# A change to a kernel

A Trainium2 kernel in raw Bass. Each change is traced through the code before it is run; then its result is given, and at the end why.

## The inputs

From the reference program:

~~~python
D_MODEL = 1024
BATCH = 1
SEQ = 256
DEPTH = 1
CHUNK = 64
Q_BLOCK = 128
TOKEN_BLOCK = 128
EPS = 1e-6
SB_HEADS = 8
SB_HEAD_DIM = 64
SB_WIDTH = SB_HEADS * SB_HEAD_DIM
MLA_HEADS = 8
MLA_NOPE_DIM = 64
MLA_ROPE_DIM = 32
MLA_QK_DIM = MLA_NOPE_DIM + MLA_ROPE_DIM
MLA_V_DIM = 64
MLA_Q_RANK = 384
MLA_KV_RANK = 256
MLA_WIDTH = MLA_HEADS * MLA_V_DIM
ROPE_THETA = 10000.0
MIX_WIDTH = SB_WIDTH + MLA_WIDTH
IN_SPLITS = (SB_WIDTH, 2 * SB_WIDTH, 3 * SB_WIDTH,
             3 * SB_WIDTH + MLA_Q_RANK,
             3 * SB_WIDTH + MLA_Q_RANK + MLA_KV_RANK)
IN_PROJ_WIDTH = 3 * SB_WIDTH + MLA_Q_RANK + MLA_KV_RANK + MLA_ROPE_DIM
PEER_HEADS = 8
PEER_N_KEYS = 128
PEER_N_EXPERTS = PEER_N_KEYS * PEER_N_KEYS
PEER_KEY_DIM = 256
PEER_HALF_DIM = PEER_KEY_DIM // 2
PEER_TOPK = 16
DEPTH_2 = 2
GRID_W = 64
CTX_LEN = 256
FOURIER_WIDTH = D_MODEL // 4
FOURIER_GROUPS = 4
FOURIER_GROUP_DIM = FOURIER_WIDTH // FOURIER_GROUPS
DIFF_WIDTH = D_MODEL - FOURIER_WIDTH
def setup_inputs(seed=0):
    out = dict(first_inputs(seed))
    for name, value in second_inputs(seed + 1).items():
        if name != "x":
            out[name + "_2"] = value
    return out
def setup_inputs(seed=0):
    import zlib
    import numpy as np
    out = dict(_drawn_inputs(seed))
    spreads = {}
    factors = {'cq_norm': 5.559,
     'ckv_norm': 3.715,
     'q_norm': 4.879,
     'k_norm': 4.94,
     'sb_out_norm': 4.996,
     'mla_out_norm': 5.003,
     'ffn_norm': 8.0,
     'peer_w_q': 4.932,
     'peer_sub_keys': 4.917,
     'peer_u': 5.431,
     'peer_v': 4.919,
     'mix_norm_g_2': 2.792,
     'ev_lambda_q2_2': 8.0,
     'ev_lambda_k2_2': 8.0,
     'ev_subln_g_2': 25.98,
     'od_pw1_b_2': 43.292,
     'od_dw_b_2': 34.499,
     'od_ln_g_2': 91.336,
     'od_ln_b_2': 200.0,
     'od_pw2_b_2': 156.907,
     'ada_b_2': 3.474,
     'ffn_norm_g_2': 8.0,
     'ev_lambda_q1_2': 6.025,
     'ev_lambda_k1_2': 3.77}
    for name, (base, spread) in spreads.items():
        noise = np.random.default_rng([zlib.crc32(name.encode()), seed]).standard_normal(out[name].shape)
        drawn = base * np.exp(spread * noise) if base else spread * noise
        out[name] = __import__('jax').numpy.asarray(drawn.astype(out[name].dtype))
    for name, factor in factors.items():
        out[name] = (out[name] * factor).astype(out[name].dtype)
    return out
~~~

## The kernel

This version passes the check below. Parts that the changes do not touch are left out, as marked.

~~~python
from contextlib import ExitStack
import numpy as np
import concourse.bass as bass
from concourse import mybir
ALU = mybir.AluOpType
ACT = mybir.ActivationFunctionType
F32 = mybir.dt.float32
F32R = mybir.dt.float32r
I32 = mybir.dt.int32
U32 = mybir.dt.uint32
AX = mybir.AxisListType
P = 128
T = 256
# ... lines 14 to 21 left out
NKEY, TOPK, PH = 128, 16, 8
J = 128
# ... lines 24 to 28 left out
CONV = 31
# ... lines 30 to 37 left out
NB = 4
LAMBDA_INIT = 0.2
FF_PEEL, FF_UNROLL, FF_LOOPS = 3, 4, 4
GB = 4
ROUND = 12582912.0
ADA_U = 32
# ... lines 44 to 53 left out
    for layer in range(2):
# ... lines 55 to 83 left out
def plan_groups():
# ... lines 85 to 87 left out
    for i, new, one, two_, three, four in attention_rounds():
# ... lines 89 to 92 left out
        if one is not None:
            g.append(("t", one))
        if new is not None:
            g.append(("qkT", new))
        if one is not None:
            g.append(("s", one))
# ... lines 99 to 105 left out
    g += [("uw", c) for c in range(UT, J)]
    g += [("g", c) for c in range(T // GB)]
# ... lines 108 to 124 left out
TILES = plan_tiles()
GROUPS = plan_groups()
TILE_NO = {name: n for n, name in enumerate(TILES)}
GROUP_NO = {name: n for n, name in enumerate(GROUPS)}
assert len(TILE_NO) == len(TILES) and len(GROUP_NO) == len(GROUPS)
# ... lines 130 to 132 left out
def squares_before(k):
    return sum((n + 1) // 2 for n in NORM_CHUNKS[:k])
BY_POOL = ("in", "pq", "u", "ek", "ev", "eq", "ef", "pw1", "a", "b")
# ... lines 136 to 143 stand in the diff
    return sum(by_pool(t) for t in TILES[:n])
def dve_no(n):
    return split_no(n) - pool_no(n)
# ... lines 147 to 150 left out
LAST_TILE |= {("uw", c): TILE_NO["u", c] for c in range(UT, J)}
# ... lines 152 to 156 left out
LAST_TILE |= {("vs", q): TILE_NO["v", J - 1] for q in range(4)}
# ... lines 158 to 165 left out
PARAMS = [("attn_norm", 8), ("cq_norm", 3), ("ckv_norm", 2), ("sb_out_norm", 4), ("mla_out_norm", 4),
          ("ffn_norm", 8), ("ada_b", 96), ("mix_norm_g", 16), ("ffn_norm_g", 16), ("subln", 1),
          ("pw1_b", 16), ("dw_w", PE_CONV[0] * CONV), ("dw_p", len(PE_CONV) * TAPG * 4), ("dw_b", 8), ("ln_g", 8), ("ln_b", 8), ("pw2_b", 8),
          ("final_g", 8), ("cc", 16), ("lambdas", 4), ("q_norm", 96), ("k_norm", 96), ("fw", 128)]
CONSTS = [("ident", 128), ("iota", 128), ("ntri", 128), ("nones", 128),
          ("mask", ATT), ("invf", 16), ("eye32", 32)]
CONSTS2 = [("cos", T), ("sin", T), ("dc", 128), ("ds", 128), ("ct", 2 * T), ("nst", 2 * T)]
# ... lines 173 to 178 left out
def build(nc, d):
    with ExitStack() as ctx:
# ... lines 181 to 186 left out
        arena = sb("arena", [P, J * T])
# ... lines 188 to 195 left out
        fgh, fgl = (nc.alloc_sbuf_tensor_at(name, [P, 2, T], F32R, offset=arena_at + 4 * (J * T - n * 2 * T))
# ... lines 197 to 207 left out
        rT = sb("rT", [P, 4, T])
# ... lines 209 to 215 left out
        acc_all = ctx.enter_context(nc.psum_tensor("acc_all", [P, 2048], F32))
        acc = [acc_all[:, 512 * i:512 * (i + 1)] for i in range(4)]
# ... lines 218 to 222 left out
        ident, iota = con("ident"), con("iota")
        ntri, nones, mask = con("ntri"), con("nones"), con("mask")
        def cut(spec, base=0):
# ... lines 226 to 269 left out
        oneA = sq[:, 0:2 * GB * P].rearrange("p (b g n) -> p b g n", b=2, g=GB)
        oneB = sq[:, 1024:1024 + 2 * GB * P].rearrange("p (b g n) -> p b g n", b=2, g=GB)
# ... lines 272 to 357 left out
        rows_by_dve, rows_by_act, rows_by_pool = sem("rows_by_dve"), sem("rows_by_act"), sem("rows_by_pool")
        distances = sem("distances")
        ada_used = sem("ada_used")
        ada_in = [sem(f"ada_in{i}") for i in range(2)]
        c_spread = sem("c_spread")
        ada_ready = sem("ada_ready")
# ... lines 364 to 386 left out
        def used(eng, n, it=None, per=0):
            eng.wait_ge(tile_used, at(it, per, split_no, n + 1))
        def split_high(n, it=None, per=0):
            eng, q = nc.scalar, split_no(n)
            s, u = use(n, NS)
            eng.wait_ge(tile_ready[s], at(it, per, lambda m: 16 * (m // NS + 1), n))
            if q >= 2:
                eng.wait_ge(tile_used, at(it, per, split_no, n) - 1)
            nc.scalar.activation(wh[:, q % 2, :], ring[:, s, :], ACT.Copy).then_inc(high_ready, 1)
        def split_low(eng, n, it=None, per=0):
            q = split_no(n)
            eng.wait_ge(high_ready, at(it, per, split_no, n) + 1)
            if q >= 2:
                eng.wait_ge(tile_used, at(it, per, split_no, n) - 1)
            mine = low_by_pool if by_pool(TILES[n]) else low_by_dve
            eng.tensor_tensor(wl[:, q % 2, :], ring[:, n % NS, :], wh[:, q % 2, :], ALU.subtract)\
                .then_inc(mine, 1)
        def low_ready(eng, n, it=None, per=0):
# ... lines 405 to 425 left out
        def up_no(layer, f, it=None):
# ... lines 427 to 433 left out
            def do(self, ins):
                ins.then_inc(self.s, 1)
                self.n += 1
                self.eng.wait_ge(self.s, self.n)
# ... lines 438 to 448 left out
        def _(sp):
# ... lines 450 to 453 left out
            def released(n, it=None, per=0):
                kind, c = TILES[n][0:2]
                if is_split(n):
                    low_ready(sp, n, it, per)
                elif kind == "sk":
                    full(sp, ("ss", 1, 2 * c + 1))
                elif kind == "wo" and c < 4:
                    sp.wait_ge(wo_first, c + 1)
                elif kind == "wo":
                    full(sp, ("wo", c - 4))
                else:
                    full(sp, (kind, c // 2))
            def load(n, it=None, per=0):
                name = TILES[n]
# ... lines 468 to 486 left out
            def load_ada(m, it=None):
                if m >= 2:
                    sp.wait_ge(ada_used, m - 1 if it is None else it * 2 + (m - 1))
# ... lines 490 to 497 left out
            while n < len(TILES):
                kind = TILES[n][0]
# ... lines 500 to 504 left out
                if kind == "u" and TILES[n][1] == NS:
# ... lines 506 to 510 left out
                elif kind == "u" and TILES[n][1] == UT:
# ... lines 512 to 515 left out
                elif kind == "v" and TILES[n][1] == NS:
                    full(sp, ("g", T // GB - 1))
                    load_ada(ADA_U)
                    load_ada(ADA_U + 1)
                    count = J // NS - 1
                    with sp.Fori(0, count) as it:
                        load_both(n, ADA_U + 2, it)
                    n += NS * count
                elif kind == "a" and TILES[n][2] == FF_PEEL:
                    with sp.Fori(0, FF_LOOPS) as it:
                        for i in range(3 * FF_UNROLL):
                            load(n + i, it, 3 * FF_UNROLL)
                    n += 3 * FF_UNROLL * FF_LOOPS
                else:
                    load(n)
# ... lines 531 to 536 left out
        def _(pe):
# ... lines 538 to 585 left out
            def features(ps, kind, c, src, chunks=(0, 1), ready=None):
                for m in chunks:
                    w = w8(tile(kind, 2 * c + m))
# ... lines 589 to 594 left out
            def split_product(n, products, starts=(), low_first=False, it=None, per=0, turn=None, weights_move=False,
                              release=True):
                b = split_no(n) % 2
                def one(out, w, a, start=False, stop=False):
# ... lines 599 to 601 left out
                for q, (out, cols, hi, lo) in enumerate(products):
                    if turn is not None and q % 2 == 0 and q < KC:
                        pe.wait_ge(h_low, 4 * turn + q // 2 + 1)
                    one(out, wh[:, b, cols], hi, start=(q in starts))
                    if not low_first:
                        one(out, wh[:, b, cols], lo)
                low_ready(pe, n, it, per)
                for out, cols, hi, lo in products:
                    if low_first:
                        one(out, wh[:, b, cols], lo)
                    last = one(out, wl[:, b, cols], hi, stop=True)
# ... lines 613 to 619 left out
            def split_features(kind, c, groups, turn=None, chunks=(0, 1)):
                banks = [(bank(name), parts) for name, parts in groups]
                for m in chunks:
                    split_product(TILE_NO[kind, 2 * c + m],
# ... lines 624 to 626 left out
            def split_tokens(tiles, width, blocks):
                at_k, starts = 0, range(0)
                for n in tiles:
                    per = SLOT // width
                    if n == tiles[0]:
                        first = {}
                        for q, (out, bank_no, parts, tb) in enumerate(blocks):
                            first.setdefault(bank_no, q * per)
                        starts = first.values()
# ... lines 636 to 653 left out
            def spread(bank_no, last=None):
                for k in range(4):
                    last = mm(acc[bank_no][:, k * P:(k + 1) * P],
                              csil[:, 4 * (bank_no % 2) + k, bank_no // 2:bank_no // 2 + 1].broadcast_to([P, P]), ident,
                              start=True, stop=True)
                return last
            def keep_busy(n):
# ... lines 661 to 667 stand in the diff
                if c < 8:
                    split_features("in", c, [(("in", c), h_parts)], turn=0 if c == IN_ORDER[0] else None)
                else:
# ... lines 671 to 721 left out
            for i, new, one, two_, three, four in attention_rounds():
                if three is not None:
                    ps = bank(("pT", three))
                    pe.wait_ge(probs, three + 1)
                    for n in range(3):
                        last = nc.tensor.transpose(ps[:, n * P:(n + 1) * P], two["E"][:, three % 2, n * P:(n + 1) * P], ident)
# ... lines 728 to 733 stand in the diff
                    if new == 0:
                        pe.wait_ge(qk_ready, 2)
# ... lines 736 to 741 left out
                if one is not None:
                    ps = bank(("s", one))
                    drained(pe, ("qkT", one))
                    w = qkT[0:QKD, one, :]
                    mm(ps[:, 0:P], w[:, 0:P], w[:, T:T + P], start=True, stop=True)
                    fills(mm(ps[:, P:ATT], w[:, P:T], w[:, T:2 * T], start=True, stop=True), ("s", one))
                if three is not None:
# ... lines 749 to 754 left out
                    outputs(acc[1], lambda tb: sbv[:, tb, 64 * three:64 * three + 64], two["pa"][:, three % 2, :], three)\
                        .then_inc(o_done, 1)
                if four is not None:
# ... lines 758 to 760 left out
                    outputs(acc[3], lambda tb: vt[:, tb, four, :], two["PT"][:, four % 2, :], four).then_inc(mo_done, 1)
            norm(3, 4)
            norm(4, 4)
            def output_half(ps, n, k0):
                w = tile("wo", n).rearrange("p (k n) -> p k n", k=4)
                for m in range(2):
                    for k in range(4):
                        last = mm(ps[:, m * T:(m + 1) * T], w[:, k, m * P:(m + 1) * P], mixed[:, k0 + k, :],
                                  start=(k0 + m + k == 0), stop=(k0 + k == 7), skip_group_check=True)
# ... lines 770 to 830 left out
            for c in range(T // GB):
                ps = bank(("g", c))
                pe.wait_ge(rows_by_dve, c + 1)
                pe.wait_ge(rows_by_act, c + 1)
                pe.wait_ge(rows_by_pool, c + 1)
                for g in range(GB):
                    last = mm(ps[:, g * P:(g + 1) * P], oneA[:, c % 2, g, :], oneB[:, c % 2, g, :], start=True, stop=True)
# ... lines 838 to 840 left out
            def expert_out(it=None, first=False):
                for j in range(KC):
# ... lines 843 to 853 left out
                    products(hh, wh, start=first and j == 0)
# ... lines 855 to 857 left out
            expert_out(first=True)
            with pe.Fori(1, J // KC) as it:
                expert_out(it)
            for q in range(4):
# ... lines 862 to 864 left out
                for m in range(2):
                    c = 2 * q + m
                    for tb in range(TB):
# ... lines 868 to 873 stand in the diff
            split_features("ef", 0, [(("f", 0), h_parts)])
            norm(7, KC)
            def keys_of(ps, m, parts, release):
                return split_product(TILE_NO["ek", m], [(ps[:, m * T:(m + 1) * T], chunk(k), *parts(k)) for k in range(KC)],
                                     (0,) if m == 0 else (), release=release)
            k0 = bank(("k", 0))
            keys_of(k0, 0, h_parts, False)
            pe.wait_ge(late_loaded, 32)
            drained(pe, ("f", 0))
            for tb in range(TB):
                ps = bank(("fy", tb))
                for n, m in enumerate(("dc", "ds")):
# ... lines 886 to 889 left out
            fills(keys_of(k0, 1, h_parts, False), ("k", 0))
# ... lines 891 to 916 left out
            split_tokens([TILE_NO["ev", 2 + m] for m in range(4)], 512,
                         [(acc[2 * s + tb][:, :], (s, tb), parts, tb) for s, parts in enumerate((hc_parts, h_parts))
                          for tb in range(TB)])
            pe.wait_ge(rotated, 2)
            for what, i in diff_order():
# ... lines 922 to 927 left out
                elif what == "aT":
# ... lines 929 to 933 left out
                    for s in range(4):
                        last = nc.tensor.transpose(acc[i % 2][:, s * P:(s + 1) * P], E01[0][i % 3][:, s * P:(s + 1) * P], ident)
                    last.then_inc(aT_made, 1)
                elif what == "o2":
# ... lines 938 to 940 left out
                    for s in range(4):
                        last = mm(acc[2][:, 0:T], vall[:, s, i * VD:(i + 1) * VD], aT[i % 2][:, s, :],
# ... lines 943 to 1045 left out
            keep_busy(9)
# ... lines 1047 to 1053 left out
        def _(act):
            st = Steps(act, act_step)
            A = nc.scalar.activation
            def norm(k, src, n, waits, prev=None, piece_ready=None, gain=None, shift=None, first=None, first_at=0, second_at=2):
# ... lines 1058 to 1062 left out
                if shift is not None:
                    A(raw_h[:, :, T:T + 1], shift.unsqueeze(2), ACT.Copy).then_inc(shift_high, 1)
                if prev is not None:
                    full(act, prev)
                for q in range((n + 1) // 2):
                    if first is not None and q == first_at:
                        split_high(first)
                    if first is not None and q == second_at:
                        split_high(first + 1)
# ... lines 1072 to 1107 left out
            def inverse_to_bank(k):
                if k >= BY_LOGS:
                    A(psr[GROUP_NO["norm", k] % NB][:, T:2 * T], rms[:, :], ACT.Exp, scale=-0.5).then_inc(inverse_moved, 1)
                    return
                act.wait_ge(inverted, IN_BANK.index(k) + 1)
# ... lines 1113 to 1120 stand in the diff
                A(csil[:, :, :], par("cc").rearrange("p (k n) -> p k n", k=KC), ACT.Silu).then_inc(c_silu, 1)
                ps = full(act, ("lam",))
                drains(A(small[:, 2:4], ps[:, 0:2], ACT.Exp), ("lam",))
# ... lines 1124 to 1135 left out
            def highs_after(*names):
                for name in names:
                    if is_split(TILE_NO[name] + 2):
                        split_high(TILE_NO[name] + 2)
# ... lines 1140 to 1155 left out
            for c in IN_ORDER:
# ... lines 1157 to 1164 left out
                elif c < 4:
                    ins = A(sbk[:, 2 * c - 4:2 * c - 2, :], ps[:, :], ACT.Copy)
                elif c < 6:
                    ins = A(sbv[:, c - 4, :], ps[:, :], ACT.Copy)
                elif c == 6:
                    ins = A(cq[:, 0:2, :], ps[:, :], ACT.Copy)
                elif c == 7:
# ... lines 1172 to 1185 left out
                elif c == 8:
# ... lines 1187 to 1196 left out
            for i, new, one, two_, three, four in attention_rounds():
# ... lines 1198 to 1229 left out
                if three is not None and three % 2:
                    act.wait_ge(o_done, three + 1)
                    A(sbT[:, three // 2, :], acc[1][:, 0:T], ACT.Copy).then_inc(o_moved, 1)
# ... lines 1233 to 1235 left out
                if four is not None and four % 2:
                    act.wait_ge(mo_done, four + 1)
                    A(mlaT[:, four // 2, :], acc[3][:, 0:T], ACT.Copy).then_inc(mo_moved, 1)
# ... lines 1239 to 1242 left out
            norm(5, x[:, :, :], KC, [], prev=("norm", 4), piece_ready=lambda q: drained(act, ("wo", q)),
                 gain=par("ffn_norm"), first=TILE_NO["pq", 0], first_at=3, second_at=3)
# ... lines 1245 to 1256 left out
            split_high(TILE_NO["u", 0])
            split_high(TILE_NO["u", 1])
# ... lines 1259 to 1264 left out
            def activate(it):
                for i in range(NB):
                    n = t0 + 2 * i
                    b = (g0 + i) % NB
                    for m in (n + 2, n + 3):
                        split_high(m, it, 2 * NB)
                    used(act, n + 1, it, 2 * NB)
                    A(arena[:, bass.ds(it * (NB * 512) + i * 512, 512)], psr[b][:, :], ACT.Gelu).then_inc(bank_drained[b], 1)
            def gelu_pair(c, it=None):
                for n in (c, c + 1):
                    b, ub = use(GROUP_NO["uw", n], NB)
# ... lines 1276 to 1282 stand in the diff
                    if it is not None or is_split(n + 2):
                        split_high(n + 2, it, NB)
                    used(act, n, it, NB)
# ... lines 1286 to 1291 stand in the diff
                    activate(it)
                act.wait_ge(router_max, tb + 1)
                A(r_b[:, :, :], r_b[:, :, :], ACT.Exp).then_inc(router_exp, 1)
            for n in range(2):
                ps = full(act, ("rt", n))
                A(rT[:, 3, n * P:(n + 1) * P], ps[:, 2 * P:3 * P], ACT.Copy, scale=-1.0)
                drains(A(rT[:, 0:3, n * P:(n + 1) * P], ps[:, 0:3 * P].rearrange("p (q t) -> p q t", q=3), ACT.Copy),
                       ("rt", n))
            nc.scalar.preload_act_table_set("gelu_and_others")
# ... lines 1301 to 1308 stand in the diff
                    full(act, ("g", g_no - 2))
                mine = (0, GB - 1) if g_no % 2 else (GB - 1,)
                for g in mine:
                    ins = A(oneA[:, g_no % 2, g, :], iota, ACT.Abs, scale=-1.0, bias=rT[:, 0, t + g:t + g + 1])
                ins.then_inc(distances, 1)
                act.wait_ge(distances, g_no + 1)
                for g in mine:
                    row = oneA[:, g_no % 2, g, :]
                    ins = A(row, row, ACT.Relu, scale=rT[:, 3, t + g:t + g + 1], bias=rT[:, 2, t + g:t + g + 1])
                ins.then_inc(rows_by_act, 1)
# ... lines 1319 to 1325 stand in the diff
                a = j * T if it is None else it * (KC * T) + j * T
                part = arena[:, a:a + T] if it is None else arena[:, bass.ds(a, T)]
                A(hh[:, j % KC, :], part, ACT.Copy).then_inc(c_high, 1)
            for i in range(NB):
                drained(act, ("g", T // GB - 1 - i))
            c_highs(0)
            c_highs(1)
            def step(j, it=None):
                used(act, t0 + j, it, KC)
                c_highs(j + 2, it)
                split_high(t0 + j + 2, it, KC)
            with act.Fori(0, J // KC - 1) as it:
                for j in range(KC):
                    step(j, it)
            for j in range(J - KC, J - 2):
                step(j)
            used(act, TILE_NO["v", J - 1])
            for half in range(2):
                drains(A(vtok[:, half, :], full(act, ("vs", half))[:, :], ACT.Copy), ("vs", half))
            act.wait_ge(ada_ready, 1)
            logs_ready()
            norm(6, x[:, :, :], KC, [], prev=None, piece_ready=lambda q: drained(act, ("vt", q)),
                 gain=gsc[:, 1, :], shift=mod(0, 0), first=TILE_NO["eq", 0])
# ... lines 1349 to 1393 left out
            for s in range(4):
                A(vall[:, s, 0:512], acc[s][:, :], ACT.Copy).then_inc(values_in, 1)
            for what, i in diff_order():
# ... lines 1397 to 1406 left out
                elif what == "aT":
# ... lines 1408 to 1410 left out
                    A(aT[i // 2 % 2][:, :, (i % 2) * P:(i % 2 + 1) * P],
                      acc[i % 2][:, :].rearrange("p (s t) -> p s t", s=4), ACT.Copy).then_inc(aT_moved, 1)
                elif what == "o2":
                    act.wait_ge(o2_made, i + 1)
                    A(osq[:, i, :], acc[2][:, 0:T], ACT.Square)
                    A(oT[:, i, :], acc[2][:, 0:T], ACT.Copy).then_inc(o2_moved, 1)
            act.wait_ge(o_summed, H2)
            inverse_root(small[:, 20:32], small[:, 8:20], acc[3][:, 0:4 * H2:2], VD).then_inc(o_root, 1)
# ... lines 1419 to 1494 left out
            def replicas(c):
# ... lines 1496 to 1498 left out
                for b in range(4):
                    act.wait_ge(rep_made, 4 * n + b + 1)
                    A(rep[:, n % 2, b, :], acc[b][:, 0:REPW], ACT.Copy).then_inc(rep_moved, 1)
# ... lines 1502 to 1524 left out
        def _(dve):
            V = nc.vector
            st = Steps(dve, dve_step)
            TT, TS, STT = V.tensor_tensor, V.tensor_scalar, V.scalar_tensor_tensor
            def norm(k, n=D, out=None):
# ... lines 1530 to 1533 left out
                if k in IN_BANK:
                    TS(ms[:, :], ps[:, 0:T], 1.0 / n, EPS, ALU.mult, ALU.add).then_inc(mean_made, 1)
                    dve.wait_ge(root, k + 1)
                    V.reciprocal(rinv[:, :], rms[:, :]).then_inc(inverted, 1)
                    dve.wait_ge(inverted, IN_BANK.index(k) + 1)
                    return
                drains(TS(ms[:, :], ps[:, 0:T], 1.0 / n, EPS, ALU.mult, ALU.add), ("norm", k))
# ... lines 1541 to 1617 left out
            V.memset(eps, EPS).then_inc(ones_made, 1)
            V.memset(ones, 1.0).then_inc(ones_made, 1)
# ... lines 1620 to 1656 left out
            for n, (src, gname) in enumerate(((qt, "q_norm"), (kt, "k_norm"))):
# ... lines 1658 to 1669 left out
                TS(hm, hm, 1.0 / QKD, EPS, ALU.mult, ALU.add).then_inc(head_ms, 1)
# ... lines 1671 to 1682 left out
            for i, new, one, two_, three, four in attention_rounds():
                if two_ is not None:
# ... lines 1685 to 1693 left out
                    TS(e[:, P:ATT], e[:, P:ATT], sm(b, 7), None, ALU.mult).then_inc(probs, 1)
                if one is not None:
                    ps = full(dve, ("t", one))
                    drained(dve, ("z", one))
                    drains(TT(two["la"][:, one % 2, :], ps[:, 0:ATT], two["dd"][:, one % 2, :], ALU.add), ("t", one))
# ... lines 1699 to 1707 left out
                if one is not None:
# ... lines 1709 to 1713 left out
                    TS(stat[:, b, 2:4], stat[:, b, 0:2], -QKD ** -0.5, None, ALU.mult).then_inc(neg_max, 1)
# ... lines 1715 to 1735 left out
            def top16(vals, idx, rows):
                for m, r in enumerate(rows):
                    ins = V.max(vals[:, m, 0:8], r)
                st.do(ins)
                for m, r in enumerate(rows):
                    V.max_index(idx[:, m, 0:8], vals[:, m, 0:8], r)
                for m, r in enumerate(rows):
                    ins = V.match_replace(out=r, in_to_replace=vals[:, m, 0:8], in_values=r, imm_value=-3.0e38)
                st.do(ins)
                for m, r in enumerate(rows):
                    ins = V.max(vals[:, m, 8:16], r)
                st.do(ins)
                for m, r in enumerate(rows):
                    ins = V.max_index(idx[:, m, 8:16], vals[:, m, 8:16], r)
                st.do(ins)
            s_h = r_s[:, :, :].rearrange("p (h c) k -> p h c k", c=2)
            i_at = acc[1][:, 256:512]
            i_h = i_at.rearrange("p (h c k) -> p h c k", h=PH, c=2)
            steps = acc[1][:, 0:TOPK]
            st.do(V.tensor_copy(steps, iota[:, 0:TOPK]))
            for tb in range(TB):
# ... lines 1757 to 1759 left out
                st.do(V.tensor_copy(i_at, a2r["iu"].bitcast(U32)))
                first = acc[1][:, 128:256].rearrange("p (h k) -> p h k", h=PH)
                st.do(V.tensor_copy(first, s_h[:, :, 0, :]))
                st.do(TT(cand.rearrange("p h (a b) -> p h a b", a=TOPK),
                         first.unsqueeze(3).broadcast_to([P, PH, TOPK, TOPK]),
                         s_h[:, :, 1, :].unsqueeze(2).broadcast_to([P, PH, TOPK, TOPK]), ALU.add))
                top16(r_b, r_bu, [cand[:, m, :] for m in range(PH)])
                st.do(V.tensor_copy(small[:, 40:48], r_b[:, :, 0]))
                TT(r_b[:, :, :], r_b[:, :, :], small[:, 40:48].unsqueeze(2).broadcast_to([P, PH, TOPK]),
                   ALU.subtract).then_inc(router_max, 1)
                flat = a2r["bu"].bitcast(U32)
                TS(r_au[:, 0, :], flat, 4, None, ALU.logical_shift_right)
                st.do(TS(r_au[:, 1, :], flat, 15, None, ALU.bitwise_and))
                st.do(V.tensor_copy(r_ab[:, :, :], r_au[:, :, :]))
                for c in range(2):
                    st.do(TT(oh, steps.unsqueeze(1).broadcast_to([P, PH * TOPK, TOPK]),
                             r_ab[:, c, :].unsqueeze(2).broadcast_to([P, PH * TOPK, TOPK]), ALU.is_equal))
                    o4 = a2["oh"].rearrange("p (h k a) -> p h k a", h=PH, k=TOPK)
                    st.do(TT(o4, o4, i_h[:, :, c, :].unsqueeze(2).broadcast_to([P, PH, TOPK, TOPK]), ALU.mult))
                    st.do(V.tensor_reduce(r_out[:, tb, c, :], oh, AX.X, ALU.add))
                dve.wait_ge(router_exp, tb + 1)
                st.do(V.tensor_reduce(small[:, 48:56], r_b[:, :, :], AX.X, ALU.add))
                st.do(V.reciprocal(small[:, 48:56], small[:, 48:56]))
                TT(r_out[:, tb, 2, :].rearrange("p (h k) -> p h k", h=PH), r_b[:, :, :],
                   small[:, 48:56].unsqueeze(2).broadcast_to([P, PH, TOPK]), ALU.mult).then_inc(routed, 1)
            def modulation(m):
# ... lines 1786 to 1790 left out
                STT(out=w, in0=w, scalar=1.0, in1=c_rows[0], op0=ALU.mult, op1=ALU.mult,
                    accum_out=ada[:, m, 0:1]).then_inc(ada_used, 1)
            def biases():
                dve.wait_ge(ada_used, NADA)
                ada_b = par("ada_b")
                st.do(TT(ada[:, 0:2 * KC, 1], ada[:, 0:2 * KC, 1], ada_b[:, 0:2 * KC], ALU.add))
                TT(ada[:, :, 0], ada[:, :, 0], ada_b, ALU.add).then_inc(ada_ready, 1)
            def gains():
                dve.wait_ge(ada_ready, 1)
# ... lines 1800 to 1802 left out
                    st.do(STT(out=gsc[:, n, :], in0=mod(layer, part, col), scalar=1.0,
                              in1=g[:, 8 * layer:8 * layer + 8], op0=ALU.add, op1=ALU.mult))
            other = arena[:, J * T - D:J * T]
# ... lines 1806 to 1834 stand in the diff
                for i in range(NB):
                    onto(it, i)
                    rows_of(it * (NB * GB) + (i + 2) * GB, i % 2)
            for i in range(NB):
                onto(n_it - 1, i)
                if i < 2:
                    rows_of(T - 2 * GB + i * GB, i)
            t0 = TILE_NO["v", 0]
            def c_lows(j, it=None):
                a = j * T if it is None else it * (KC * T) + j * T
                part = arena[:, a:a + T] if it is None else arena[:, bass.ds(a, T)]
                dve.wait_ge(c_high, j + 1 if it is None else it * KC + (j + 1))
                TT(hl[:, j % KC, :], part, hh[:, j % KC, :], ALU.subtract).then_inc(c_low, 1)
            def step(j, it=None):
                used(dve, t0 + j, it, KC)
                c_lows(j + 2, it)
                split_low(nc.vector, t0 + j + 2, it, KC)
            for j in range(2):
                c_lows(j)
                split_low(nc.vector, t0 + j)
            for j in range(J - 2):
                step(j)
                if j % 2 == 0:
                    modulation(ADA_U + j // 2)
# ... lines 1859 to 1861 left out
            used(dve, TILE_NO["v", J - 1])
            for half in range(2):
                drains(V.tensor_copy(vtok[:, 2 + half, :], full(dve, ("vs", 2 + half))[:, :]), ("vs", 2 + half))
# ... lines 1865 to 1878 left out
            for m in range(4):
                used(dve, TILE_NO["eq", m])
                raw_shift(small[:, 8 + m:9 + m], acc[m])
                st.do(TT(qf[:, m, :], acc[m][:, 0:T], rinv[:, :], ALU.mult))
                st.do(TS(qf[:, m, :], qf[:, m, :], small[:, 8 + m:9 + m], None, ALU.add))
# ... lines 1884 to 1887 left out
            for n in range(2):
# ... lines 1889 to 1892 left out
                for r in range(0, P, 64):
                    V.tensor_copy(rot[r:r + 32, :, :], src[r + 32:r + 64, :, :])
                    ins = V.tensor_copy(rot[r + 32:r + 64, :, :], src[r:r + 32, :, :])
# ... lines 1896 to 1899 left out
                TT(rot[:, :, :], rot[:, :, :], c2["sin"].unsqueeze(1).broadcast_to([P, H2, T]), ALU.mult)
                st.do(TT(src, src, c2["cos"].unsqueeze(1).broadcast_to([P, H2, T]), ALU.mult))
# ... lines 1902 to 1904 left out
            for i in range(2 * H2 + 1):
                if i < 2 * H2:
# ... lines 1907 to 1911 left out
                    TS(stat[:, b, 2:4], stat[:, b, 0:2], -SBD ** -0.5, None, ALU.mult).then_inc(neg_max2, 1)
                if i >= 1:
# ... lines 1914 to 1917 left out
                    st.do(V.reciprocal(stat[:, b, 6:8], stat[:, b, 4:6]))
                    st.do(TT(sm(b, 7), sm(b, 7), lam_s, ALU.mult))
                    e0, e1 = E01[0][n % 3], E01[1][n % 3]
                    st.do(TS(e1, e1, sm(b, 7), None, ALU.mult))
# ... lines 1922 to 1924 left out
            for p_ in range(3):
                part = slice(4 * p_, 4 * p_ + 4)
                TT(roots[:, part, :], ident.unsqueeze(1).broadcast_to([P, 4, P]),
                   small[:, 20 + 4 * p_:24 + 4 * p_].unsqueeze(2).broadcast_to([P, 4, P]), ALU.mult).then_inc(o_spread, 1)
# ... lines 1929 to 1947 left out
            def ffn(layer):
# ... lines 1949 to 1954 left out
                def step(f, it=None):
                    ga, gb = GROUP_NO["fa", layer, f], GROUP_NO["fb", layer, f]
                    ba, bb = ga % NB, gb % NB
                    if f > 1:
                        dve.wait_ge(a_right, up_no(layer, f, it))
                        TT(fs[:, f % 2, :], psr[ba][:, 0:T], rights[0], ALU.add).then_inc(bank_drained[ba], 1)
                        split_low(nc.vector, TILE_NO["d", layer, f - 1], it, per)
                    q = NF * layer + f + 1
                    if f < 2 and it is None:
# ... lines 1964 to 1967 left out
                        def gate():
# ... lines 1969 to 1976 left out
                        if f == 0:
                            raw_low_parts(TILE_NO["a", layer, 1])
                            rescale_b()
                            def second():
# ... lines 1981 to 1987 stand in the diff
                            gated_low()
                        return
# ... lines 1990 to 1996 left out
                    if it is None and f == NF - 1:
                        split_low(nc.vector, TILE_NO["d", layer, NF - 1])
# ... lines 1999 to 2003 left out
                for f in range(KC):
# ... lines 2005 to 2008 left out
                    STT(out=x[:, f, :], in0=acc[f // 2][:, (f % 2) * T:(f % 2 + 1) * T],
# ... lines 2010 to 2025 left out
            def gate(c):
                if c < 2:
                    used(dve, TILE_NO["pw1", 2 * c + 1])
                    for m in range(2):
                        n = 2 * m + c
                        raw_shift(small[:, 8 + n:9 + n], acc[2 * c + m], pb[:, 2 * c + m:2 * c + m + 1])
                    TT(csig[:, c, :], acc[2 * c + 1][:, 0:T], rinv[:, :], ALU.mult).then_inc(rescaled, 1)
                    up = upad[:, c, PADL:PADL + T]
                    st.do(TT(up, acc[2 * c][:, 0:T], rinv[:, :], ALU.mult))
# ... lines 2035 to 2043 left out
            def convolve(k0, k1):
                n = len(chunks)
                with dve.Fori(k0, k1) as k:
                    for i, c in enumerate(chunks):
                        dve.wait_ge(dve_step, k * n + (st.n + i - k0 * n - n + 1))
                        STT(out=cv[:, c, :], in0=upad[:, c, bass.ds(k, T)], scalar=dw[:, bass.ds(k + c * CONV, 1)],
                            in1=cv[:, c, :], op0=ALU.mult, op1=ALU.add).then_inc(dve_step, 1)
                st.n += (k1 - k0) * n
            for c in chunks:
                gate(c)
            for c in chunks:
                if c < 2:
                    dve.wait_ge(gated_raw, c + 1)
                else:
                    drained(dve, ("pw1", c))
# ... lines 2059 to 2067 stand in the diff
            nc.vector.nop().then_inc(conv_sum, 1)
            ps = full(dve, ("mean", 0))
            for c in range(0, KC, 2):
                STT(out=xc[:, c:c + 2, :], in0=ps[:, 0:T].unsqueeze(1).broadcast_to([P, 2, T]), scalar=-1.0 / D,
# ... lines 2072 to 2079 left out
            for c in range(4):
                ps = full(dve, ("pw2", c))
                for m in range(2):
                    f = 2 * c + m
                    ins = TS(cv2[:, f, :], ps[:, m * T:(m + 1) * T], par("pw2_b")[:, f:f + 1],
# ... lines 2085 to 2102 left out
        def _(pool):
            def lows(n, count):
                with pool.Fori(0, count // 4) as it:
                    for i in range(4):
                        split_low(nc.gpsimd, n + i, it, 4)
                for i in range(count - count % 4, count):
                    split_low(nc.gpsimd, n + i)
            split_low(nc.gpsimd, 0)
            pool.wait_ge(h_low, 4)
            split_low(nc.gpsimd, 1)
            lows(2, 16)
            lows(TILE_NO["pq", 4], 12)
            lows(TILE_NO["u", 0], J)
            drained(pool, ("rt", 0))
            drained(pool, ("rt", 1))
            pool.wait_ge(ada_used, ADA_U)
            for c in range(T // GB):
                if c >= 2:
                    full(pool, ("g", c - 2))
                for g in (1, 2):
                    t = c * GB + g
                    ins = nc.gpsimd.tensor_scalar(oneA[:, c % 2, g, :], iota, rT[:, 0, t:t + 1], rT[:, 2, t:t + 1],
                                                  ALU.is_equal, ALU.mult)
# ... lines 2126 to 2135 left out
            def diagonal(n):
                for _ in range(min(n, len(pieces))):
                    i, k = pieces.pop(0)
                    nc.gpsimd.tensor_tensor(
                        diag[:, i, k * TAPG // 2:(k + 1) * TAPG // 2, :].rearrange("p k (b n) -> p (k b) n", n=32),
                        con("eye32").unsqueeze(1).broadcast_to([P, half, 32]),
                        dw[:, i, k * half:(k + 1) * half].unsqueeze(2).broadcast_to([P, half, 32]),
                        ALU.mult).then_inc(diagonals, 1)
# ... lines 2144 to 2149 stand in the diff
                    if layer == 0 and it is None:
                        if f == 2:
                            nc.gpsimd.memset(a4["up"], 0.0).then_inc(padded, 1)
# ... lines 2153 to 2158 left out
def constants():
# ... lines 2160 to 2162 left out
    c = {"ident": np.eye(P), "iota": np.broadcast_to(p, (P, P)),
# ... lines 2164 to 2167 left out
    c["invf"] = np.broadcast_to(inv.astype(f), (P, 16))
# ... lines 2169 to 2175 left out
    c["ds"] = np.kron(np.eye(2), np.sin(a) / 8)
# ... lines 2177 to 2192 left out
def kernel(**inputs):
# ... lines 2194 to 2205 left out
    for n, k in enumerate(("q1", "k1", "q2", "k2")):
# ... lines 2207 to 2209 left out
    dw[:CONV] = a["od_dw_w_2"][0].reshape(CONV, KC, P)
# ... lines 2211 to 2255 left out
~~~

## The check

Each version is built for the chip and then run in the instruction-level simulator with its race detector on. The run must end, and the outputs must be finite and agree with the reference within bounds. A version can fail by a data race, a semaphore race, a deadlock, NaN or inf, wrong values, a read of memory that it has not written, or a refusal by the build. The simulator fills memory that was never written with NaN and refuses most reads of bytes that still belong to an earlier tile.

## Change 1, to the kernel above

~~~diff
--- before.py
+++ after.py
@@ -136,8 +136,9 @@
 BY_DVE = ("v", "d")
 RAW_TILES = [(kind, c) for kind in ("pq", "eq", "pw1") for c in range(4)]
 RAW_TILES += [(kind, layer, f) for layer in range(2) for f in range(2) for kind in ("a", "b")]
+FIRST_DOWN = [("d", layer, 0) for layer in range(2)]
 def by_pool(t):
-    return t[0] in BY_POOL and t not in RAW_TILES
+    return t[0] in BY_POOL and t not in RAW_TILES or t in FIRST_DOWN
 def split_no(n):
     return sum(t[0] in BY_POOL + BY_DVE for t in TILES[:n])
 def pool_no(n):
@@ -661,7 +662,7 @@
                 for _ in range(n):
                     mm(acc[3][:, 0:P], ones, ones, start=True, stop=True)
             pe.wait_ge(ones_made, 2)
-            keep_busy(6)
+            keep_busy(9)
             norm(0, KC)
             keep_busy(18)
             def project_in(c):
@@ -728,6 +729,8 @@
                     fills(last, ("pT", three))
                 if new is not None:
                     scores(new)
+                if one == 0:
+                    keep_busy(9)
                 if one is not None:
                     log_sums(one)
                 if new is not None:
@@ -868,6 +871,8 @@
                         last = nc.tensor.transpose(ps[:, m * T + tb * P:m * T + (tb + 1) * P],
                                                    vtok[:, 2 * tb + c // 4, c % 4 * P:(c % 4 + 1) * P], ident)
                 fills(last, ("vt", q))
+            pe.wait_ge(ada_ready, 1)
+            keep_busy(5)
             for m in range(4):
                 raw_product(TILE_NO["eq", m], acc[m], T + 2, sums=6 if m == 0 else None, turn=1)
             split_features("eq", 2, [(("q", 2), h_parts)], turn=2)
@@ -1113,8 +1118,8 @@
                 A(psr[GROUP_NO["norm", k] % NB][:, T:2 * T], rinv[:, :], ACT.Copy).then_inc(inverse_moved, 1)
             nc.scalar.preload_act_table_set("sqrt_and_others")
             norm(0, x[:, :, :], KC, [], piece_ready=lambda q: act.wait_ge(x_loaded[q], 16))
+            split_high(0)
             rootof(0)
-            split_high(0)
             split_high(1)
             def silu_and_lambda():
                 act.wait_ge(small_loaded, 48)
@@ -1276,7 +1281,7 @@
                     act.wait_ge(bank_drained[b], ub + 1 if it is None else it + (ub + 1))
                 part = arena[:, c * T:(c + 2) * T] if it is None else arena[:, bass.ds(it * (NB * T) + c * T, 2 * T)]
                 A(part, part, ACT.Gelu).then_inc(activated, 1)
-            def activate_wide(first, it=None):
+            def activate_wide(first, it=None, rows=None):
                 for i in range(NB):
                     c = first + i
                     n = TILE_NO["u", c]
@@ -1286,6 +1291,8 @@
                     A(rights[i], psr[GROUP_NO["uw", c] % NB][:, T:2 * T], ACT.Copy).then_inc(right_moved, 1)
                     if i % 2 == 0 and c > UT:
                         gelu_pair(c - 2, it)
+                    if rows is not None and i == 2:
+                        rows()
             turns = UT // NB
             for tb, (lo, hi) in enumerate(((0, 3), (3, turns // 2))):
                 with act.Fori(lo, hi) as it:
@@ -1301,8 +1308,6 @@
             activate_wide(UT)
             with act.Fori(0, UT // NB - 2) as it:
                 activate_wide(UT + NB, it)
-            activate_wide(J - NB)
-            gelu_pair(J - 2)
             def weigh(g_no):
                 t = g_no * GB
                 if g_no >= 2:
@@ -1319,7 +1324,9 @@
             drained(act, ("rt", 0))
             drained(act, ("rt", 1))
             act.wait_ge(ada_used, ADA_U)
-            for c in range(T // GB):
+            activate_wide(J - NB, rows=lambda: weigh(0))
+            gelu_pair(J - 2)
+            for c in range(1, T // GB):
                 weigh(c)
             t0 = TILE_NO["v", 0]
             def c_highs(j, it=None):
@@ -1806,29 +1813,30 @@
             dve.wait_ge(c_spread, 1)
             drained(dve, ("rt", 0))
             drained(dve, ("rt", 1))
+            keys = acc[2][:, 0:P]
+            def rows_of(t, b):
+                if b == 0:
+                    TS(oneA[:, b, 0, :], keys, rT[:, 0, bass.ds(t, 1)], rT[:, 2, bass.ds(t, 1)], ALU.is_equal, ALU.mult)
+                TT(oneB[:, b, :, :], keys.unsqueeze(1).broadcast_to([P, GB, P]),
+                   rT[:, 1, bass.ds(t, GB)].unsqueeze(2).broadcast_to([P, GB, P]), ALU.is_equal).then_inc(rows_by_dve, 1)
             modulation(0)
             for c in range(UT, J):
+                if c == J - 1:
+                    st.do(V.tensor_copy(keys, iota))
+                    rows_of(0, 0)
+                    rows_of(GB, 1)
                 dve.wait_ge(right_moved, c - UT + 1)
                 drains(TT(arena[:, c * T:(c + 1) * T], psr[GROUP_NO["uw", c] % NB][:, 0:T], rights[c % NB], ALU.add),
                        ("uw", c))
                 if c % 2 == 0 and c < J - 2:
                     modulation((c - UT) // 2 + 1)
             act_out = arena[:, :].rearrange("p (j t) -> p j t", t=T)
-            keys = acc[2][:, 0:P]
-            st.do(V.tensor_copy(keys, iota))
-            def rows_of(t, b):
-                if b == 0:
-                    TS(oneA[:, b, 0, :], keys, rT[:, 0, bass.ds(t, 1)], rT[:, 2, bass.ds(t, 1)], ALU.is_equal, ALU.mult)
-                TT(oneB[:, b, :, :], keys.unsqueeze(1).broadcast_to([P, GB, P]),
-                   rT[:, 1, bass.ds(t, GB)].unsqueeze(2).broadcast_to([P, GB, P]), ALU.is_equal).then_inc(rows_by_dve, 1)
             def onto(it, i):
                 b = (GROUP_NO["g", 0] + i) % NB
                 dve.wait_ge(bank_full[b], it + bank_fills(("g", i)))
                 part = act_out[:, :, bass.ds(it * (NB * GB) + i * GB, GB)]
                 TT(part, psr[b][:, :].rearrange("p (g n) -> p n g", g=GB), part, ALU.mult)\
                     .then_inc(bank_drained[b], 1)
-            rows_of(0, 0)
-            rows_of(GB, 1)
             n_it = T // GB // NB
             dve.wait_ge(activated, UT // 2)
             with dve.Fori(0, n_it - 1) as it:
@@ -1981,7 +1989,7 @@
                                 gated_low()
                                 raw_low_parts(TILE_NO["b", layer, 1])
                             normalise((3, 5)[layer], gsc[:, (2, 4)[layer], :], mod(layer, 3),
-                                      {0: gate, 1: second, 2: lambda: split_low(nc.vector, TILE_NO["d", layer, 0])})
+                                      {0: gate, 1: second})
                         else:
                             rescale_b()
                             gate()
@@ -2059,9 +2067,10 @@
                 TS(cv[:, c, :], upad[:, c, 0:T], dw[:, c * CONV:c * CONV + 1], par("dw_b")[:, c:c + 1],
                    ALU.mult, ALU.add).then_inc(dve_step, 1)
             st.n += len(chunks)
-            taps = (1, 4, 5, 8, 12, 16, CONV)
+            taps = (1, 1, 3, 5, 8, 12, CONV)
             for i, (k0, k1) in enumerate(zip(taps, taps[1:])):
-                convolve(k0, k1)
+                if k1 > k0:
+                    convolve(k0, k1)
                 if i < len(PE_CONV):
                     gate(PE_CONV[i])
             dve.wait_ge(dve_step, st.n)
@@ -2144,6 +2153,8 @@
             def ffn(layer):
                 def step(f, it=None):
                     if f < 2 and it is None:
+                        if f:
+                            split_low(nc.gpsimd, TILE_NO["d", layer, 0])
                         return
                     for what in ("a", "b"):
                         split_low(nc.gpsimd, TILE_NO[what, layer, f], it, 3 * FF_UNROLL)
~~~

### Trace

1. The hunks, in order.
 - (a) `FIRST_DOWN` added, `by_pool` true for `("d", layer, 0)`: moves two tiles' low halves to the pool's count.
 - (b) `keep_busy(6)` becomes 9: extra products into `acc[3]`.
 - (c) `keep_busy(9)` in the attention rounds when `one == 0`: `acc[3]`.
 - (d) `pe.wait_ge(ada_ready, 1)` and `keep_busy(5)` before the `eq` products: `acc[3]`.
 - (e) `split_high(0)` moves ahead of `rootof(0)`: `wh`, `high_ready`.
 - (f) `activate_wide` gains `rows`, called at `i == 2`.
 - (g) `activate_wide(J - NB)` and `gelu_pair(J - 2)` move below the three ACT waits; `weigh(0)` runs inside the call: `right_moved`, `oneA`, `distances`, `rows_by_act`.
 - (h) On DVE, `keys` and the first two `rows_of` move into the loop at `c == J - 1`: `acc[2]`, `oneA`, `oneB`, `rows_by_dve`.
 - (i) `split_low` of the first `d` leaves DVE's `normalise` table.
 - (j) `taps` becomes (1, 1, 3, 5, 8, 12, 31), with empty spans skipped.
 - (k) the pool issues `split_low` of the first `d` at `f == 1`.

2. Hunks (a), (i), (k). `split_no` counts tiles in `BY_POOL + BY_DVE`, and both sets are unchanged, so the slot `q % 2` of `wh` and `wl` does not move. `pool_no` sums `by_pool` and `dve_no` is the remainder, so each `d` 0 tile moves from one count to the other. One producer leaves (i) and one arrives (k), with `mine` chosen by the same `by_pool`. On the pool, `f == 0` returns, `f == 1` splits `d` 0 and returns, and `f == 2` goes on to `a` and `b`. `wl` and `ring` are SBUF, so the operands are legal for the pool. The `Fori` part starts at `FF_PEEL` = 3, so the period of the loop counts still holds only ordinary `d` tiles. This closes as far as the printed counts go.

3. Hunk (e). `split_high(0)` waits for `tile_ready` of slot 0 and, with q = 0, for no `tile_used`. It increments `high_ready` first, as before, ahead of tile 1. The load of tile 0 is not shown to depend on `rootof(0)`. No fault shows.

4. Hunk (j). The old tuple had seven entries and so does the new, giving six spans. Spans: 1-1 (skipped), 1-3, 3-5, 5-8, 8-12, 12-31, covering taps 1 to 30 once. With `k0 == k1`, `st.n` would have grown by 0, so skipping loses no count. The first wait of the 1-3 span is `k * n + (st.n + i - n - n + 1)` at k0 = 1, hence `st.n - n + i + 1` for k = 1, which is chunk i's previous write. If a `gate` of hidden body adds through `st.do`, `st.n` follows it. This closes.

5. Hunks (b), (c), (d). In (b) only a count grows, on a bank that six products already filled. In (c), at `one == 0`, `outputs(acc[3], ...)` for `four` belongs to a much later round, so no live `mla` output is there. Whether `acc[3]` has another use that round stands in left-out lines. In (d), `ada_ready` comes from `biases`, which waits for `ada_used >= NADA`, so modulations that read a spread row in the banks are done; the next writer of `acc[3]` is PE itself.

6. Hunks (f) and (g) first need the size of UT. The ACT blocks are `activate_wide(UT)`, `Fori(0, UT // NB - 2)` and `activate_wide(J - NB)`, which is UT/4 blocks of four, and they must cover UT to J = 128. So J - UT = UT and UT = 64. Each trip i does `A(rights[i], ..., ACT.Copy).then_inc(right_moved, 1)`. After `activate_wide(64)` the count is 4. The loop has 14 trips, adding 56, so `right_moved` is 60 when the loop ends. Chunks 64 to 123 are then served.

7. ACT's order after the change: `drained(act, ("rt", 0))`, `drained(act, ("rt", 1))`, `act.wait_ge(ada_used, ADA_U)` with `ADA_U = 32`, and only then `activate_wide(J - NB, rows=...)`. Question: can `ada_used` reach 32 while `right_moved` stands at 60?

8. `ada_used` is incremented in `modulation` by `accum_out=ada[:, m, 0:1]).then_inc(ada_used, 1)`. DVE issues `modulation(0)` before the loop, then `if c % 2 == 0 and c < J - 2: modulation((c - UT) // 2 + 1)` after each even chunk's sum. First trips: c = 64 needs `right_moved >= 1` and then issues modulation 1; c = 66 issues modulation 2. Middle: c = 96 needs 33 and issues modulation 17. c = 122 needs 59 and issues modulation 30. After it 31 modulations, 0 to 30, have been issued, so `ada_used` is 31. c = 123 needs 60, which is met, and issues none. c = 124 begins with `dve.wait_ge(right_moved, c - UT + 1)`, that is 61; only past that wait comes modulation 31, the 32nd.

9. Could another increment supply the 32nd? Lines inside `modulation` are left out, but the totals bound them. `load_ada(m)` waits `ada_used >= m - 1`, one per modulation, and `biases` waits `NADA`. The v phase starts at `modulation(ADA_U + j // 2)`, so exactly modulations 0 to 31 belong to this phase. `ada_b` has 96 columns, consistent with 32 here and 64 later. An extra increment per modulation would break this one-for-one numbering. The count of 31 stands.

10. Could another instruction supply `right_moved` 61? Its printed increment is in `activate_wide`, and the DVE wait counts one per chunk from 1 at c = 64. The 61st belongs to i = 0 of `activate_wide(124)`, which is behind ACT's wait on `ada_used`. ACT issues in program order on its queue; the Trainium skill describes the ScalarE and VectorE queues as strict FIFO, so neither can pass its own wait.

11. The cycle is therefore closed: ACT waits for `ada_used` 32, which needs DVE past c = 124; DVE waits for `right_moved` 61, which needs ACT past that wait. Before the change ACT ran `activate_wide(J - NB)` first, so DVE got 61 to 64 and reached modulation 31. The other engines cannot break it: the pool also waits `ada_used >= ADA_U`, and PE waits for `rows_by_dve`, `rows_by_act` and `rows_by_pool` before its `g` products.

12. Hunk (h) for completeness. At c = 127 all of modulations 0 to 31 precede on DVE in program order; whether a wait or an explicit drain covers their reads of `acc[2]` before it is overwritten stands in left-out lines. `keys` is copied under `st.do`, which waits before `rows_of` reads it. `rows_of` at c = 127 writes `oneA` and `oneB` after modulation 31, and `rT` was waited for by the two `drained` lines. `rows_by_dve` would still gain two increments before the `onto` loop. This part closes as far as the printed lines go, although DVE never arrives at it.

13. Weighing. The cross wait at chunk 124 depends on program order and fixed counts only, so it happens on every schedule. Nothing found earlier in the program fails. Hidden uses of `acc[3]` in the attention rounds are a lesser doubt. The forecast is that ACT and DVE stop for ever, with `ada_used` at 31 and `right_moved` at 60.

Verdict before the run: it deadlocks (chance of passing: 3 in 100).

### Result

The version deadlocked.

~~~text
DeadlockException: Deadlock detected!
simulate(): machine quiescent with 30 timeline(s) still parked — deadlock:
  core 0 I-12395: parked on SemWait { wait: SyncWait { sync_type: semaphore, id: 104, ant_name: Some("high_ready"), wait_mode: sem_ge_reg, wait_value: None, wait_reg: Some("Pool_tmp_12392") }, receive_overhead_ns: 8 }
  core 0 I-2443: parked on SemWait { wait: SyncWait { sync_type: semaphore, id: 104, ant_name: Some("high_ready"), wait_mode: sem_ge_reg, wait_value: None, wait_reg: Some("PE_tmp_2440") }, receive_overhead_ns: 29 }
  core 0 I-296: parked on SemWait { wait: SyncWait { sync_type: semaphore, id: 105, ant_name: Some("low_by_pool"), wait_mode: sem_ge_imm, wait_value: Some(157), wait_reg: None }, receive_overhead_ns: 0 }
  core 0 I-7496: parked on SemWait { wait: SyncWait { sync_type: semaphore, id: 178, ant_name: Some("ada_used"), wait_mode: sem_ge_imm, wait_value: Some(32), wait_reg: None }, receive_overhead_ns: 4 }
[cut]
~~~

## Trying a fix

Step 11 found it: the parked `ada_used` wait for 32 is ACT's guard above `activate_wide(J - NB, ...)`, with `right_moved` at 60; the cut print omits the latter. Only `weigh(0)` needs the guard, so it belongs inside `rows`, after `right_moved` 61 to 63.

~~~diff
--- before.py
+++ after.py
@@ -1324,6 +1324,8 @@
             drained(act, ("rt", 0))
             drained(act, ("rt", 1))
-            act.wait_ge(ada_used, ADA_U)
-            activate_wide(J - NB, rows=lambda: weigh(0))
+            def first_rows():
+                act.wait_ge(ada_used, ADA_U)
+                weigh(0)
+            activate_wide(J - NB, rows=first_rows)
             gelu_pair(J - 2)
             for c in range(1, T // GB):
~~~

At `i == 2` ACT has already raised `right_moved` to 63, so DVE can finish chunk 124 and issue modulation 31, which brings `ada_used` to 32. `weigh(0)` still writes `oneA` only after that wait, and every later `weigh` follows it in order. No count changes. What remains is a fault that the deadlock hid, most likely in the extra `acc[3]` products or the moved `split_low`, whose surroundings are partly left out. Chance of passing: 87 in 100.

The patched version failed with a data race.

~~~text
RaceCondition: Single-core race (core 0)
WRITE(ring) without proper synchronization with prior op READ(ring) which is DVE instruction #1311, but this WRITE is only synchronized with DVE instructions through #1310. The current op is SDMA packets on HWDGE queue of SP (qSPDynamicHW) engines 0,1,2,3,4,5,6,7,8,9,10,11,12,13,14,15 (#457 on engine 0).
Prior Instruction I-11503 : DVE TensorTensor wait:S[tile_used]>=R[DVE_tmp_11500] out=[dt.float32r@wl_set:[[2048, 128], [1, 1024]]] in=[dt.float32@ring_set:[[4096, 128], [1, 1024]], dt.float32r@wh_set:[[2048, 128], [1, 1024]]] op=AluOpType.subtract  update:S[low_by_dve]++1
[cut]
~~~

### A second try, on top of the first

The deadlock is gone and a fault that it hid shows. A load on SP can overwrite a `ring` slot while a DVE `split_low` still reads it; its register wait places that read likely in the feed-forward loop. `ring` has rows of 4096, so four slots of 1024. By the likely tile order, `a` 3 replaces `d` 0. In SP's `Fori` `released` picks its semaphore from the first trip's tile. `FIRST_DOWN` makes that `low_by_pool`, while trips 1 to 3 replace `d` 4, 8 and 12, which DVE splits. Step 2 looked at the loop's own tiles, not at those they replace. The repair must wait for `d` 0 on the pool and for `d` 4it on DVE. From `d` 1, DVE adds 4it, so the bound is `dve_no(n) + 4 * it`. No other printed look-back reaches a tile of `FIRST_DOWN`.

~~~diff
--- before.py
+++ after.py
@@ -455,5 +455,8 @@
             def released(n, it=None, per=0):
                 kind, c = TILES[n][0:2]
-                if is_split(n):
+                if it is not None and TILES[n] in FIRST_DOWN:
+                    sp.wait_ge(low_by_pool, pool_no(n) + 1)
+                    sp.wait_ge(low_by_dve, it * FF_UNROLL + dve_no(n))
+                elif is_split(n):
                     low_ready(sp, n, it, per)
                 elif kind == "sk":
~~~

Trip 0 waits for the pool's split of `d` 0 and for DVE counts already due; trip it waits for the DVE split of `d` 4it, the bound in force before the change. Each semaphore is raised by one engine in order, so increments beyond the bound follow the counted ones and do not race. The risk is that `low_by_dve` counts raw tiles otherwise than `dve_no`, or that a left-out loop holds the same slip. Chance of passing: 86 in 100.

The patched version passed the check.

The run bears out the two repairs taken together: the deadlock and the race are gone, and nothing behind them fails, though the version was not run on a chip. The patch cures both faults and keeps every part of the change. The fourth right copy of the last block now follows ACT's `ada_used` wait. The second try inferred tile order and the bodies of `load` and `low_ready` from left-out lines; the pass fits that. The two waits in `released` were not tested apart.

## Why change 1 failed

Two rules decide the case, both from the code. Each queue runs in order, so ACT cannot raise a count that DVE needs from behind a wait for DVE's later work. Before the change `activate_wide(J - NB)` came ahead of that wait. A chip would hang too (not run): the Trainium skill's PSUM page calls the ScalarE and VectorE queues strict FIFO.

The second rule concerns the loader. Code inside `Fori` is written once, so `by_pool(TILES[n])` chooses one semaphore when the kernel is built, from the tile of the first trip. Where nothing else orders the load, one wait on a count of splits can serve all trips only if its bound covers the split of the replaced tile in each of them. Before the change every `d` tile was split by DVE, so the looped release was sound. `FIRST_DOWN` made `d` 0 an exception, and a later trip then lacked the order of the load after DVE's read of the slot.

The trace in hindsight. The forecast was right, and by the true cause of the deadlock. Steps 7, 8 and 10 decided it, and they hold: 31 modulations against 32, and `right_moved` 60 against 61.

Step 11 names the pool's `ada_used` wait and PE's `rows_by_dve` wait; both stand in the code, but the message shows Pool and PE parked earlier, on `high_ready`. Step 9 rested on left-out lines of `modulation`, and the printed park at 32 supports it.

Step 2 closed hunk (a) too early. It checked the tiles that the loops split, and did not trace the loader's `released` waits, which look back at tiles already in the ring. By the inferred tile order, its sentence that the period of the loop counts holds only ordinary `d` tiles is false for that look-back, which begins at `d` 0. The run of the first patch showed the race there. Steps 3 and 5 left unseen lines open; the patched version's pass reports no fault in them.

To carry over. When a block that increments a semaphore is moved below a wait on another engine's count, recount whether that engine can reach the count without the increments of the moved block. When one tile moves to another engine's count, also check each loop that looks back at that tile: its wait is fixed by the first trip and has to hold for the later ones.
